# A change to a kernel

A Trainium2 kernel in raw Bass. Each change is traced through the code before it is run; then its result is given, and at the end why.

## The inputs

From the reference program:

~~~python
D_MODEL = 1024
BATCH = 1
SEQ = 256
DEPTH = 2
HEAD_DIM = 64
Q_BLOCK = 128
GLA_HEADS = 4
GLA_DK = 64
GLA_DV = 128
GLA_GATE_RANK = 16
GLA_GATE_TAU = 16.0
GLA_CHUNK = 64
DSA_HEADS = 8
IDX_HEADS = 8
IDX_DIM = 64
DSA_TOPK_MAX = 256
FOX_HEADS = 8
FORGET_BIAS_MEAN = 2.0
DIL_HEADS = 8
DIL_PATTERNS = ((128, 1), (512, 4), (2048, 16))
REL_BUCKETS = 32
REL_MAX_DIST = 2048
REL_HEADS = 8
D_FF = 2816
N_EXPERTS = 8
TOP_K = 2
D_FF_EXPERT = 3584
ALPHA = (2 * DEPTH) ** 0.25
BETA = (8 * DEPTH) ** -0.25
LN_EPS = 1e-5
AB_SPLITS = (GLA_HEADS * GLA_DK, GLA_HEADS * GLA_DK, GLA_HEADS * GLA_DV, GLA_HEADS * GLA_DV, GLA_GATE_RANK,
             DSA_HEADS * HEAD_DIM, DSA_HEADS * HEAD_DIM, DSA_HEADS * HEAD_DIM,
             IDX_HEADS * IDX_DIM, IDX_DIM, IDX_HEADS)
CD_SPLITS = (FOX_HEADS * HEAD_DIM, FOX_HEADS * HEAD_DIM, FOX_HEADS * HEAD_DIM, FOX_HEADS,
             DIL_HEADS * HEAD_DIM, DIL_HEADS * HEAD_DIM, DIL_HEADS * HEAD_DIM)
W_AB = sum(AB_SPLITS)
def setup_inputs(seed=0):
    out = dict(first_inputs(seed))
    for name, value in second_inputs(seed + 1).items():
        if name != "x":
            out[name + "_2"] = value
    return out
def setup_inputs(seed=0):
    import zlib
    import numpy as np
    out = dict(_drawn_inputs(seed))
    spreads = {}
    factors = {'b_gate_a': 4.054,
     'g_norm_a': 8.0,
     'b_forget': 33.664,
     'mix_norm_g_2': 5.167,
     'conv_b_2': 9.813,
     'conv_ln_g_2': 18.81,
     'conv_ln_b_2': 19.562,
     'ffn_norm_g_2': 3.972,
     'final_norm_g_2': 7.738}
    for name, (base, spread) in spreads.items():
        noise = np.random.default_rng([zlib.crc32(name.encode()), seed]).standard_normal(out[name].shape)
        drawn = base * np.exp(spread * noise) if base else spread * noise
        out[name] = jnp.asarray(drawn.astype(out[name].dtype))
    for name, factor in factors.items():
        out[name] = (out[name] * factor).astype(out[name].dtype)
    return out
~~~

## The kernel

This version passes the check below. Parts that the changes do not touch are left out, as marked.

~~~python
import concourse.bass as bass
from concourse import mybir
from contextlib import ExitStack
F32 = mybir.dt.float32
F32R = mybir.dt.float32r
I32 = mybir.dt.int32
U32 = mybir.dt.uint32
ALU = mybir.AluOpType
ACT = mybir.ActivationFunctionType
AX = mybir.AxisListType
P = 128
T = 256
TT = T // P
D = 1024
KT = D // P
H = 8
HD = 64
# ... lines 18 to 27 left out
REL = 384
CONV = 31
# ... lines 30 to 35 left out
NARROW = 168
# ... lines 37 to 45 left out
    return up_unit(c + 1) if c < NCH_M - 1 else L_BODY - 5
SILU_AT = [up_unit(c) + 1 + AHEAD for c in range(NCH_M)]
GATE_AT = [up_unit(c) + 3 + AHEAD for c in range(NCH_M)]
COPY_AT = [turn_unit(c) + AHEAD + (c < NCH_M - 1) for c in range(NCH_M)]
ADDED_AT = [5, 5, 6, 6]
# ... lines 51 to 62 stand in the diff
          mix_norm_g_2, w_in_2, rel_bias_2, conv_w_2, conv_b_2, conv_ln_g_2, conv_ln_b_2, w_out_2,
          ffn_norm_g_2, w_gate_2, w_up_2, w_down_2, final_norm_g_2,
          c_ident, c_cum, c_causal, c_iota, c_onehot, c_rowadd, c_rowsel, out):
    ctx = ExitStack()
    with ctx:
        def sb(name, shape, dt=F32):
            return ctx.enter_context(nc.sbuf_tensor(name, shape, dt))
        def sem(name):
            return ctx.enter_context(nc.semaphore(name))
# ... lines 72 to 76 left out
        xTh = sb("xTh", [P, KT, T], F32R)
        xTl = sb("xTl", [P, KT, T], F32R)
        wnh = sb("wnh", [P, KT * NARROW], F32R)
        wnl = sb("wnl", [P, KT * NARROW], F32R)
        lnw = sb("lnw", [P, 2, D])
        y = sb("y", [P, TT, D])
        ident = sb("ident", [P, P])
        cum = sb("cum", [P, TT, T])
        causal = sb("causal", [P, T])
# ... lines 86 to 88 left out
        bias = sb("bias", [P, H, T])
        bforget = sb("bforget", [8, 1])
        gnorm = sb("gnorm", [P, P])
        cw = sb("cw", [P, 4, 32])
        third_low_at = nc.sbuf_base
        tq = sb("tq", [P, 4, T])
        nr = sb("nr", [P, TT, 512])
        wl3 = nc.alloc_sbuf_tensor_at("wl3", [P, UW], F32R, offset=third_low_at)
        tk = sb("tk", [P, 4, T])
        nv = sb("nv", [P, TT, 512])
        ta = sb("ta", [P, 4, T])
        tb = sb("tb", [P, 4, T])
        nw = sb("nw", [P, TT, 512])
# ... lines 102 to 107 left out
        lg = sb("lg", [P, 2, 512])
        third_at = nc.sbuf_base
        pr = sb("pr", [P, 2, 512])
        pT = sb("pT", [P, 2, 512])
# ... lines 112 to 124 left out
        psum = ctx.enter_context(nc.psum_tensor("psum", [P, 8, 512], F32))
        bank = [psum[:, i, :] for i in range(8)]
        def pair_banks(i, n):
            return psum[:, 2 * (i % 2):2 * (i % 2) + 2, 0:n]
        rel_dram = nc.dram_tensor("rel_scratch", (3, P, H, REL), F32, kind="Internal").ap()
# ... lines 130 to 137 left out
        nvf = nv.rearrange("p t n -> p (t n)")
        gko = nvf[:, 0:768].rearrange("p (c t) -> p c t", c=2)
        wnraw = yf[:, 0:KT * NARROW]
        def early(w):
            return w[:, 0:KT * 152].rearrange("p (k n) -> p k n", k=KT)
# ... lines 143 to 148 stand in the diff
        convg = score.rearrange("p t n -> p (t n)")
        convb = gnat.rearrange("p t n -> p (t n)")
        mixg = lg.rearrange("p a n -> p (a n)")
        hs = tk[:, 0:2, :]
        hn = tk[:, 2:4, :]
        mTh, mTl = (w[:, 0:8 * P].rearrange("p (c f t) -> p c f t", c=2, f=4) for w in (wnh, wnl))
        mh = tk.rearrange("p c t -> p (c t)")[:, 0:FM]
# ... lines 156 to 160 left out
        negmax = small[:, 0:4]
        rsum = small[:, 8:40]
        rinv = small[:, 240:256]
# ... lines 164 to 177 left out
        lf = small[:, 192:208]
# ... lines 179 to 184 left out
        nfT = gnat[0:8, 0, :]
# ... lines 186 to 197 left out
        late_in = sem("late_constants")
        rel_out = sem("rel_rows_out")
        rel_in = [sem(f"rel_bias_in_{i}") for i in range(3)]
# ... lines 201 to 204 left out
        step_done = sem("step_done")
        step_evac = sem("step_copied")
# ... lines 207 to 211 left out
        ls_b = sem("log_sigmoid_ready")
# ... lines 213 to 220 left out
        a_scores = sem("scores_ready")
        a_max = sem("max_ready")
        a_exp = sem("probs_ready")
        a_tr = sem("probs_transposed")
# ... lines 225 to 231 stand in the diff
        x_ready = sem("norm_ready")
        sums_first = sem("sums_first_tile_ready")
        rs_ask = sem("variance_ready")
        rs_got = sem("rstd_ready")
# ... lines 236 to 267 left out
        conv_in = sem("conv_in_ready")
        conv_done = sem("conv_done")
# ... lines 270 to 300 left out
            def at(self, s, n, more=0, rounds=0):
                self.s, self.n, self.more, self.rounds = s, n, more, rounds
        upad = gA[:, :, 0:CONV - 1 + T]
# ... lines 304 to 385 left out
        def _(pe):
            halves = Split()
            steps = [0]
            trs = [0]
            fresh = []
            sums = [0]
            freed = []
            def first_of(ins):
                if freed:
                    ins.then_inc(freed.pop(), 1)
            def split_unit(form):
                u_, loads, i, n = halves.place()
                pe.wait_ge(taken[halves.s][u_], loads)
                w_h, w_l = upper_half[i], lower_half[i]
                if form == "cols":
                    return (w_h.rearrange("p (k n) -> p k n", k=KT), w_l.rearrange("p (k n) -> p k n", k=KT))
                return (w_h.rearrange("p (k n) -> p k n", k=2), w_l.rearrange("p (k n) -> p k n", k=2))
            def split_done():
                freed.append(split_used[halves.s])
            def thirds(o, ws, xs, first, final, turned=False):
                a, b_ = (ws, xs) if not turned else (xs, ws)
                last = pe.matmul(o, a[0], b_[0], start=first, stop=False)
                first_of(last)
                pe.matmul(o, a[0], b_[1], start=False, stop=False)
                return pe.matmul(o, a[1], b_[0], start=False, stop=final)
            def step_bank():
                j = steps[0]
                steps[0] += 1
# ... lines 414 to 423 stand in the diff
                        last = thirds(ps[:, c * T:(c + 1) * T], (h_[:, k, n], l_[:, k, n]), (xTh[:, k, :], xTl[:, k, :]),
# ... lines 425 to 434 stand in the diff
                                      k == 0, k == KT - 1, turned=True)
                last.then_inc(step_done, 1)
                split_done()
            def narrow(part, c0, n):
                ps = step_bank()
                for k in range(KT):
# ... lines 441 to 443 left out
                last.then_inc(step_done, 1)
                pe.wait_ge(step_evac, steps[0])
                ps = step_bank()
                for t in range(TT):
                    last = pe.transpose(ps[:, t * n:(t + 1) * n], nt[0:n, t * P:(t + 1) * P], ident[0:n, 0:n])
                last.then_inc(step_done, 1)
            def transposes(src, n=None, ks=range(KT)):
                for t in range(TT):
                    if n == 0:
                        pe.wait_ge(x_in_sem[t], 16)
                    elif n is not None:
                        pe.wait_ge(x_ready if t else x_half, n)
                    for k in ks:
                        last = pe.transpose(bank[k // 2][:, (k % 2) * T + t * P:(k % 2) * T + (t + 1) * P],
                                            src[:, t, k * P:(k + 1) * P], ident[:, :])
                        first_of(last)
                        if t == 1 and k % 2 == 1:
                            last.then_inc(tr_done, 1)
                fresh.append((trs[0], ks))
                trs[0] += len(ks) // 2
            def need(k):
                if fresh and k % 2 == 0:
                    before, ks = fresh[0]
# ... lines 467 to 469 left out
            def attention(a, q, k, v, between=None, masked=False, forget=False):
                def scores(g):
                    i = g - 8 * a
                    t, hp, n = i // 4, i % 4, P * (i // 4 + 1)
                    if g >= 2:
                        pe.wait_ge(a_max, g - 1)
                    for hh in range(2):
                        rows = slice(HD * hh, HD * hh + HD)
# ... lines 478 to 488 left out
                def turn(g):
                    t = (g - 8 * a) // 4
                    pe.wait_ge(a_exp, g + 1)
                    if g >= 2:
                        pe.wait_ge(a_pT, g - 1)
# ... lines 494 to 499 left out
                    last.then_inc(a_tr, 1)
                def values(g):
                    i = g - 8 * a
                    t, hp = i // 4, i % 4
                    pe.wait_ge(a_pT, g + 1)
                    if hp == 0 and a > 0:
                        pe.wait_ge(a_done, 2 * (a - 1) + t + 1)
# ... lines 507 to 512 left out
                    last.then_inc(a_pv, 1)
                for g in range(8 * a, 8 * a + 10):
                    if g < 8 * a + 8:
                        scores(g)
                    if g == 8 * a + 1 and between is not None:
                        between()
                        pe.wait_ge(step_evac, steps[0])
                    if 8 * a < g <= 8 * a + 8:
# ... lines 521 to 526 stand in the diff
                    h_, l_ = split_unit("rows")
                    for kk, t in ([(kk, t) for kk in range(2) for t in range(TT)] if j < 3 else
                                  [(kk, t) for t in range(TT) for kk in range(2)]):
                        k = 2 * j + kk
                        if t == 0:
                            need(k)
                        m = slice(t * P, (t + 1) * P)
                        for n in range(2):
                            c = slice(n * 512, (n + 1) * 512)
                            last = thirds(bank[4 + 2 * t + n][:, :], (h_[:, kk, c], l_[:, kk, c]),
                                          (xTh[:, k, m], xTl[:, k, m]), k == 0, k == KT - 1, turned=True)
                        if k == KT - 1:
                            last.then_inc(sums_done if t else sums_first, 1)
                    split_done()
                sums[0] += 3 in js
            def up(s, ft, shift=0):
                for w in range(2):
                    h_, l_ = split_unit("cols")
                    for f in range(2):
                        ps = bank[(ft + f) % 4]
# ... lines 547 to 556 left out
            def down(s, c, first, final, shift=0):
                h_, l_ = split_unit("rows")
# ... lines 559 to 612 left out
            for i in range(8):
# ... lines 614 to 618 left out
                for hh in range(2):
                    rows = slice(HD * hh, HD * hh + HD)
# ... lines 621 to 626 left out
            ps = step_bank()
# ... lines 628 to 655 left out
            pe.wait_ge(step_evac, 14)
# ... lines 657 to 664 left out
            def values_projected():
# ... lines 666 to 670 left out
            pe.wait_ge(step_evac, steps[0])
            pe.wait_ge(mask_ready, 1)
            attention(0, tq, tk, nv, values_projected_0, masked=True)
            pe.wait_ge(a_done, 2)
            transposes(u)
            out_projection()
            transposes(x, 1)
# ... lines 678 to 703 stand in the diff
            pe.wait_ge(route_ready, 1)
            ps = step_bank()
            pe.matmul(ps[:, 0:8], cum[:, 0, 0:P], chosen[:, 0:8], start=True, stop=True)
            pe.matmul(ps[:, 8:16], cum[:, 0, P:T], chosen[:, 0:8], start=True, stop=False)
            pe.matmul(ps[:, 8:16], cum[:, 1, P:T], chosen[:, 8:16], start=False, stop=True)
            pe.matmul(ps[0:1, 16:24], ones[:, 0:1], chosen[:, 0:8], start=True, stop=False)
            pe.matmul(ps[0:1, 16:24], ones[:, 0:1], chosen[:, 8:16], start=False, stop=True).then_inc(step_done, 1)
# ... lines 711 to 726 left out
            pe.wait_ge(step_evac, steps[0])
# ... lines 728 to 735 left out
            def expert_up(c, w, j, e):
                if c >= 1 and j == 0:
                    pe.wait_ge(m_gate if w else m_silu, e * NCH_M + c)
                h_, l_ = unit("wide")
# ... lines 740 to 757 left out
            def expert_down(c, e):
                for j in range(2):
                    h_, l_ = unit("rows")
# ... lines 761 to 810 left out
            pe.wait_ge(late_in, 80)
            for i in range(4):
                if i == 0:
                    ps = step_bank()
                last = pe.transpose(ps[:, i * 32:(i + 1) * 32], convw[:, i * P:(i + 1) * P], ident[0:32, 0:32])
            last.then_inc(step_done, 1)
            halves.at(0, LENGTHS[0], trips * L_BODY, trips * (L_BODY // UNITS))
            for _ in range(AHEAD):
                proj_transposed()
            halves.at(1, 0)
            for _ in range(5):
# ... lines 822 to 828 stand in the diff
                    last = pe.transpose(ps[:, c * P:(c + 1) * P], ta[:, c, t * P:(t + 1) * P], ident[:, :])
                last.then_inc(step_done, 1)
            pe.wait_ge(a_done, 8)
            transposes(u, ks=range(4))
            out_projection(range(2))
            pe.wait_ge(conv_out, 2)
            transposes(u, ks=range(4, KT))
# ... lines 836 to 839 left out
        def _(act):
            steps = [0]
            trs = [0]
            chain = [0]
            def link(ins):
                chain[0] += 1
                ins.then_inc(a_chain, 1)
                act.wait_ge(a_chain, chain[0])
            def load(dst, src):
                act.dma_start(dst, src).then_inc(consts_in, 16)
            halves = Split()
            def upper(after=None, count=0):
                u_, loads, i, n = halves.place()
                s_ = halves.s
                act.wait_ge(landed[s_][u_], loads * 16)
                if after is not None:
                    act.wait_ge(after, count)
                elif not isinstance(n, int) or n >= 2:
                    act.wait_ge(split_used[s_], n - 1)
                act.activation(upper_half[i], ring[:, u_, :], ACT.Copy).then_inc(hi_ready[s_], 1)
            def copy_transposed(gs=range(4)):
                for g in gs:
                    trs[0] += 1
                    act.wait_ge(tr_done, trs[0])
                    act.activation(xTh[:, 2 * g:2 * g + 2, :], bank[g].rearrange("p (k t) -> p k t", k=2),
                                   ACT.Copy).then_inc(tr_evac, 1)
# ... lines 866 to 870 left out
            def copy_step(dst, func=ACT.Copy, scale=1.0):
                act.activation(dst, step_out().rearrange("p (k t) -> p k t", k=2), func,
                               scale=scale).then_inc(step_evac, 1)
            def log_sigmoid_parts(ps, z, a):
# ... lines 875 to 878 left out
                act.activation(a, a, ACT.Ln, bias=1.0).then_inc(ls_a, 1)
            def attention(a, between=None):
                def exps(g):
                    t, hp, n = (g - 8 * a) // 4, (g - 8 * a) % 4, P * ((g - 8 * a) // 4 + 1)
                    act.wait_ge(a_max, g + 1)
                    if g >= 2:
                        act.wait_ge(a_tr, g - 1)
                    for hh in range(2):
                        col = (a % 2) * 16 + t * 8 + 2 * hp + hh
                        last = act.activation(pr[:, g % 2, hh * T:hh * T + n], lg[:, g % 2, hh * T:hh * T + n],
                                              ACT.Exp, bias=negmax[:, 2 * (g % 2) + hh:2 * (g % 2) + hh + 1],
                                              accum_out=rsum[:, col:col + 1])
                    last.then_inc(a_exp, 1)
                def copy(g):
                    t = (g - 8 * a) // 4
                    act.wait_ge(a_tr, g + 1)
                    if g >= 2:
                        act.wait_ge(a_pv, g - 1)
                    dst = pT[:, g % 2, :].rearrange("p (h s t) -> p h s t", h=2, s=2)[:, :, 0:t + 1, :]
                    src = bank[6 + g % 2].rearrange("p (h s t) -> p h s t", h=2, s=2)[:, :, 0:t + 1, :]
                    act.activation(dst, src, ACT.Copy).then_inc(a_pT, 1)
                if a >= 2:
                    act.wait_ge(a_done, 2 * (a - 1))
                for g in range(8 * a, 8 * a + 9):
                    if g < 8 * a + 8:
                        exps(g)
                    if g == 8 * a + 1 and between is not None:
# ... lines 906 to 911 stand in the diff
                ft = 2 * c
                for f in range(2):
                    act.wait_ge(up_done[s], ft + f + 1 + shift)
                    if ft + f >= 2:
                        act.wait_ge(gated[s], ft + f - 1 + shift)
                    act.activation(hs[:, f, :], bank[(ft + f) % 4][:, 0:T], ACT.Silu).then_inc(silu_done[s], 1)
                upper()
                for f in range(2):
# ... lines 920 to 922 left out
                    act.activation(hTh[:, c % 2, f, :], hn[:, f, :], ACT.Copy).then_inc(h_high[s], 1)
# ... lines 924 to 980 left out
            for c in range(2):
# ... lines 982 to 984 left out
                for j in range(4):
# ... lines 986 to 989 left out
                    if j > 0:
# ... lines 991 to 993 left out
                        last = act.activation(gko[:, c, o:o + 64 * j], gT[:, c, 0:64 * j], ACT.Exp,
                                              bias=gT[:, c, b_:b_ + 1], scale=-1.0)
# ... lines 996 to 1006 left out
            def copies(*dsts):
                for dst in dsts:
                    copy_step(dst)
                    upper()
# ... lines 1011 to 1013 left out
            upper()
            upper()
            upper()
            upper(sums_done, 1)
            copy_transposed()
            ffn(0)
            copy_transposed()
# ... lines 1021 to 1039 stand in the diff
            copy_transposed()
            act.activation(nt[0:8, :], step_out()[0:8, 0:T], ACT.Copy).then_inc(step_evac, 1)
            act.activation(rl, step_out()[:, 0:16], ACT.Copy).then_inc(step_evac, 1)
            act.wait_ge(gate_ask, 1)
            act.activation(e2[:, 2:4], e2[:, 0:2], ACT.Exp).then_inc(gate_got, 1)
            ps = step_out()
            link(act.activation(slot, ps[:, 0:16], ACT.Copy))
            act.activation(counts[0:1, :], ps[0:1, 16:24], ACT.Copy).then_inc(step_evac, 1)
            def gathered(n):
                for i in range(2):
                    act.wait_ge(xe_done, n * 2 + (i - 1))
                    act.activation(xTh[:, 4 * i:4 * i + 4, 0:P], bank[6 + i].rearrange("p (k t) -> p k t", k=4),
                                   ACT.Copy).then_inc(xe_ready, 1)
            def turned(n):
                act.wait_ge(pt_done, n)
                act.activation(dispT[:, :], bank[6][:, 0:T], ACT.Copy)
                act.activation(slotg[:, :], bank[7][:, 0:1], ACT.Copy).then_inc(pt_ready, 1)
# ... lines 1057 to 1130 left out
        def _(dve):
            chain = [0]
            norms = [0]
            def link(ins):
                chain[0] += 1
                ins.then_inc(v_chain, 1)
                dve.wait_ge(v_chain, chain[0])
# ... lines 1138 to 1145 left out
            def lower():
                u_, _, i, n = halves.place()
                s_ = halves.s
                dve.wait_ge(hi_ready[s_], n + 1)
                dve.tensor_tensor(lower_half[i], ring[:, u_, :], upper_half[i].bitcast(F32), ALU.subtract)\
                   .then_inc(taken[s_][u_], 1)
            trs = [0]
            def lower_transposed(gs=range(4)):
                for g in gs:
                    trs[0] += 1
                    dve.wait_ge(tr_evac, trs[0])
                    k = slice(2 * g, 2 * g + 2)
                    dve.tensor_tensor(xTl[:, k, :], bank[g].rearrange("p (k t) -> p k t", k=2),
                                      xTh[:, k, :].bitcast(F32), ALU.subtract).then_inc(tr_low, 1)
# ... lines 1160 to 1206 left out
            def rms_norm(dst, n_sq, signals, *sums):
# ... lines 1208 to 1219 left out
                for t in range(TT):
                    dve.wait_ge(rs_got, asked[t])
                    dve.scalar_tensor_tensor(dst[:, t, :], x[:, t, :], rstd[:, t:t + 1], w,
                                             ALU.mult, ALU.mult).then_inc(signals[t], 1)
            def pairs(ap, n):
                return ap.rearrange("p (h s) -> p h s", h=2)[:, :, 0:n]
            def attention(a, add, v_off, between=None, taps=0):
                for g in range(8 * a, 8 * a + 8):
                    if g == 8 * a + 2 and between is not None:
                        between()
                    t, hp, n = (g - 8 * a) // 4, (g - 8 * a) % 4, P * ((g - 8 * a) // 4 + 1)
                    dve.wait_ge(a_scores, g + 1)
                    if g >= 2:
                        dve.wait_ge(a_exp, g - 1)
                    link(dve.tensor_tensor(pairs(lg[:, g % 2, :], n), pair_banks(g, n),
                                           add(hp, T - n), ALU.add))
                    dve.tensor_reduce(negmax[:, 2 * (g % 2):2 * (g % 2) + 2], pairs(lg[:, g % 2, :], n),
                                      AX.X, ALU.max, negate=True).then_inc(a_max, 1)
                    for _ in range(taps):
                        next_tap()
                for t in range(TT):
                    dve.wait_ge(a_pv, 8 * a + 4 * (t + 1))
                    r0 = (a % 2) * 16 + t * 8
                    link(dve.reciprocal(rinv[:, t * 8:t * 8 + 8], rsum[:, r0:r0 + 8]))
                    dve.tensor_tensor(u[:, t, v_off:v_off + 512].rearrange("p (h d) -> p h d", h=8),
# ... lines 1245 to 1250 stand in the diff
                for _ in range(before):
                    lower()
                ft = 2 * c
                for f in range(2):
# ... lines 1255 to 1288 left out
            for i in range(8):
                t, hp, n = i // 4, i % 4, P * (i // 4 + 1)
# ... lines 1291 to 1354 left out
            def two_units():
                lower()
                lower()
            two_units()
            dve.wait_ge(rel_in[0], 16)
# ... lines 1360 to 1363 left out
            layer_norm(y, sums_done, 1)
            lower_transposed()
            lower()
            ffn(0)
            layer_norm(y, down_done[0], NCH_D)
            lower_transposed()
# ... lines 1370 to 1382 stand in the diff
            lower()
            dve.wait_ge(step_evac, STEPS_ROUTER)
            tiles = [slice(8 * t, 8 * t + 8) for t in range(TT)]
            def both(step):
                for t, s8 in enumerate(tiles):
# ... lines 1388 to 1391 left out
            dve.tensor_tensor(e2[:, 0:2], best[:, 1:16:8], best[:, 0:16:8], ALU.subtract).then_inc(gate_ask, 1)
# ... lines 1393 to 1395 left out
            dve.tensor_tensor(chosen, oh1, oh2, ALU.add).then_inc(route_ready, 1)
# ... lines 1397 to 1407 left out
            dve.wait_ge(step_evac, STEPS_ROUTER + 1)
# ... lines 1409 to 1451 left out
            def expert_out(n):
                dve.tensor_scalar(y[:, 0, 512:1024], bank[5][:, :], slotg[:, 0:1], None, ALU.mult).then_inc(ye_ready, 1)
            assert halves.n == LENGTHS[0] + AHEAD
            with dve.Fori(0, trips) as e:
# ... lines 1456 to 1458 left out
                for p in range(AHEAD, L_BODY + AHEAD):
# ... lines 1460 to 1472 left out
                    lower()
            dve.wait_ge(unit_used, trips * L_BODY + 1)
            expert_out(trips)
            for i in range(4):
                scatter_add(trips, i)
            halves.at(1, 0)
# ... lines 1479 to 1495 stand in the diff
                        last = dve.scalar_tensor_tensor(ta[:, c, :], upad[:, c, j:j + T], cw[:, c, j:j + 1], ta[:, c, :],
                                                        ALU.mult, ALU.add)
                link(last)
            while taps[0] < CONV - 16:
# ... lines 1500 to 1502 left out
            dve.wait_ge(rel_in[2], 16)
            attention(3, relative(), 0, two_units, taps=2)
            assert taps[0] == CONV
            dve.nop().then_inc(conv_done, 1)
            lower_transposed(range(2))
            dve.wait_ge(step_evac, STEPS_CONV)
            dve.wait_ge(late_in, 80)
            moments(lambda t: nr[:, t, :], range(TT), 512)
            for t in range(TT):
                link(dve.scalar_tensor_tensor(nr[:, t, :], nr[:, t, :], mv[:, 2 * t:2 * t + 1], convg,
                                              ALU.subtract, ALU.mult))
                dve.scalar_tensor_tensor(nr[:, t, :], nr[:, t, :], rstd[:, t:t + 1], convb,
                                         ALU.mult, ALU.add).then_inc(conv_n, 1)
# ... lines 1516 to 1525 left out
        def _(pool):
# ... lines 1527 to 1531 left out
            def bias_table(i):
                src = bass.AP(rel_dram.tensor, i * P * H * REL + P - 1, [[H * REL - 1, P], [REL, H], [1, T]])
# ... lines 1534 to 1544 left out
            def lower(s_, n):
                halves.at(s_, n)
                u_, _, i, n = halves.place()
                pool.wait_ge(hi_ready[s_], n + 1)
                pool.tensor_tensor(lower_half[i], ring[:, u_, :], upper_half[i].bitcast(F32), ALU.subtract)\
                    .then_inc(taken[s_][u_], 1)
            def link(ins):
                chain[0] += 1
                ins.then_inc(g_chain, 1)
                pool.wait_ge(g_chain, chain[0])
# ... lines 1555 to 1557 left out
            for i in range(3):
                pool.wait_ge(step_evac, 7 + i)
                pool.dma_start(rel_dram[i].rearrange("t h j -> h t j"),
                               relrow[:, i, :].unsqueeze(1).broadcast_to([H, P, REL])).then_inc(rel_out, 16)
# ... lines 1562 to 1565 left out
            pool.wait_ge(a_done, 2)
# ... lines 1567 to 1570 left out
            pool.dma_start(rowsel[:, :, :], c_rowsel).then_inc(late_in, 16)
# ... lines 1572 to 1574 left out
            pool.wait_ge(a_done, 6)
            bias_table(2)
            pool.wait_ge(late_in, 16)
            pool.dma_start(convw[0:31, :], conv_w_2[0]).then_inc(late_in, 16)
            pool.dma_start(convw[31:32, :], conv_b_2).then_inc(late_in, 16)
            pool.dma_start(convg[:, :], conv_ln_g_2.broadcast_to([P, 512])).then_inc(late_in, 16)
            pool.dma_start(convb[:, :], conv_ln_b_2.broadcast_to([P, 512])).then_inc(late_in, 16)
            lower(0, LENGTHS[0])
            rstd_tiles()
            weights(3, (ln_g[1, 1:2, :], ln_b[1, 1:2, :]))
            pool.dma_start(mixg, mix_norm_g_2.broadcast_to([P, D])).then_inc(ln_in, 16)
# ... lines 1586 to 1604 stand in the diff
            weights(6, (final_norm_g_2.rearrange("(a d) -> a d", a=1),))
            rstd_tiles()
def constants():
    import numpy as np
    t = np.arange(T)
    cum = (t[:, None] <= t[None, :]).astype(np.float32).reshape(TT, P, T).transpose(1, 0, 2)
# ... lines 1611 to 1621 left out
    rowsel = np.zeros((8, 8, P), np.float32)
    for h in range(8):
        rowsel[h, h] = 1
# ... lines 1625 to 1651 left out
~~~

## The check

Each version is built for the chip and then run in the instruction-level simulator with its race detector on. The run must end, and the outputs must be finite and agree with the reference within bounds. A version can fail by a data race, a semaphore race, a deadlock, NaN or inf, wrong values, a read of memory that it has not written, or a refusal by the build. The simulator fills memory that was never written with NaN and refuses most reads of bytes that still belong to an earlier tile.

## Change 1, to the kernel above

~~~diff
--- before.py
+++ after.py
@@ -51,12 +51,22 @@
 TURNED_AT = 9
 DISPATCH_AT = 16
 GATHERED_AT = up_unit(NCH_M - 1) + 4 + AHEAD
+CD_SCORES = [0, 1, 2, 3, 4, 5, 6, 7, 10, 11, 12, 13, 16, 16, 17, 18]
+CD_TURNED = [2, 3, 4, 5, 6, 7, 8, 9, 12, 13, 14, 15, 17, 18, 19, 20]
+CD_VALUES = [3, 4, 5, 6, 7, 8, 9, 10, 13, 14, 15, 16, 18, 19, 20, 21]
+CD_OUT_TURNED = [9, 15, 20, 22]
+CD_FIRST = 16
+def at(places, gap):
+    return [s for s, p in enumerate(places) if p == gap]
+def step_of(g):
+    t = g // 2 % 2
+    return g // 4, t, 2 * (g // 4 % 2) + g % 2, P * (t + 1)
 AB = dict(qa=0, ka=256, va=512, ra=1024, ga=1536, qb=1552, kb=2064, vb=2576, qi=3088, ki=3600, wi=3664)
 CD = dict(qc=0, kc=512, vc=1024, fc=1536, qd=1544, kd=2056, vd=2568)
 B2 = dict(q=0, k=512, v=1024, a=1536, g=2048)
 AB_ORDER = [AB["qi"], AB["qi"] + 256, AB["qa"], AB["ka"], AB["va"], AB["va"] + 256, AB["ra"], AB["ra"] + 256,
             AB["qb"], AB["qb"] + 256, AB["kb"], AB["kb"] + 256, AB["vb"], AB["vb"] + 256]
-CD_ORDER = [CD[n] + 256 * i for n in ("qc", "kc", "vc", "qd", "kd", "vd") for i in range(2)]
+CD_ORDER = [CD[n + h] + 256 * i for h in "cd" for i in range(2) for n in "qkv"]
 B2_ORDER = [B2[n] + 256 * i for n in ("a", "g", "q", "k", "v") for i in range(2)]
 def build(nc, x_in, ln_g, ln_b, rel_table, w_in_ab, w_gate_a, b_gate_a, g_norm_a, w_out_ab, w_in_cd,
           b_forget, w_out_cd, w1_dense, w3_dense, w2_dense, w_router, w1_moe, w3_moe, w2_moe,
@@ -143,6 +153,7 @@
         def later(w):
             return w[:, KT * 152:KT * NARROW].rearrange("p (k n) -> p k n", k=KT)
         hTh, hTl = (w[:, 0:4 * T].rearrange("p (c f t) -> p c f t", c=2, f=2) for w in (wnh, wnl))
+        uTh, uTl = (w[:, 0:4 * T].rearrange("p (k t) -> p k t", k=4) for w in (wnh, wnl))
         gaf = gA.rearrange("p h n -> p (h n)")
         rowsel = gaf[0:8, 0:8 * P].rearrange("p (h t) -> p h t", h=8)
         convw = gT.rearrange("p c t -> p (c t)")[0:32, :]
@@ -225,7 +236,9 @@
         a_pT = sem("probs_copied")
         a_pv = sem("probs_used")
         a_done = sem("heads_normed")
-        mix_done = sem("mixer_out_ready")
+        o_turned = sem("mixer_out_transposed")
+        o_high = sem("mixer_out_upper")
+        o_low = sem("mixer_out_lower")
         sums_done = sem("sums_ready")
         sums_evac = sem("sums_copied")
         x_half = sem("norm_first_tile_ready")
@@ -414,10 +427,12 @@
                 if j >= 2:
                     pe.wait_ge(step_evac, j - 1)
                 return bank[6 + j % 2]
-            def proj_transposed():
+            def proj_transposed(middle=None):
                 ps = step_bank()
                 h_, l_ = split_unit("cols")
                 for c in range(2):
+                    if c == 1 and middle is not None:
+                        middle()
                     n = slice(c * P, (c + 1) * P)
                     for k in range(KT):
                         need(k)
@@ -425,10 +440,12 @@
                                       k == 0, k == KT - 1)
                 last.then_inc(step_done, 1)
                 split_done()
-            def proj_natural():
+            def proj_natural(middle=None):
                 ps = step_bank()
                 h_, l_ = split_unit("cols")
                 for t in range(TT):
+                    if t == 1 and middle is not None:
+                        middle()
                     m = slice(t * P, (t + 1) * P)
                     for k in range(KT):
                         last = thirds(ps[:, t * 256:(t + 1) * 256], (h_[:, k, :], l_[:, k, :]), (xTh[:, k, m], xTl[:, k, m]),
@@ -521,6 +538,72 @@
                         turn(g - 1)
                     if g >= 8 * a + 2:
                         values(g - 2)
+            projected = {}
+            def group_scores(g, q, k, forget=False):
+                G, t, hp, n = step_of(g)
+                if g % 4 == 0:
+                    pe.wait_ge(step_evac, projected["k", G])
+                if g >= 2:
+                    pe.wait_ge(a_max, g - 1)
+                for hh in range(2):
+                    rows = slice(HD * hh, HD * hh + HD)
+                    o = bank[g % 2][:, hh * T:hh * T + n]
+                    last = pe.matmul(o, q[rows, hp, t * P:(t + 1) * P], k[rows, hp, 0:n], start=True, stop=not forget)
+                    first_of(last)
+                    if forget:
+                        last = pe.matmul(o, rowsel[:, 2 * hp + hh, :], nfT[:, 0:n], start=False, stop=True)
+                last.then_inc(a_scores, 1)
+            def group_turn(g, to, before):
+                G, t, hp, n = step_of(g)
+                pe.wait_ge(a_exp, g + 1)
+                pe.wait_ge(a_pT, before)
+                for hh in range(2):
+                    for s in range(t + 1):
+                        last = pe.transpose(to[:, (2 * hh + s) * P:(2 * hh + s + 1) * P],
+                                            pr[:, g % 2, hh * T + s * P:hh * T + (s + 1) * P], ident[:, :])
+                        first_of(last)
+                last.then_inc(a_tr, 1)
+            def group_values(g, v, to):
+                G, t, hp, n = step_of(g)
+                pe.wait_ge(a_pT, g + 1)
+                if g % 4 == 0:
+                    pe.wait_ge(step_evac, projected["v", G])
+                    pe.wait_ge(a_done, G - 1)
+                for hh in range(2):
+                    h = 2 * hp + hh
+                    o = t * 256 + (2 * (g % 2) + hh) * HD
+                    for s in range(t + 1):
+                        last = pe.matmul(to[:, o:o + HD], pT[:, g % 2, (2 * hh + s) * P:(2 * hh + s + 1) * P],
+                                         v[:, s, h * HD:(h + 1) * HD], start=(s == 0), stop=(s == t))
+                        first_of(last)
+                last.then_inc(a_pv, 1)
+            def turn_out(j, to, groups, scored):
+                pe.wait_ge(a_done, groups)
+                pe.wait_ge(a_max, scored)
+                for kk in range(2):
+                    for t in range(TT):
+                        last = pe.transpose(to[:, kk * T + t * P:kk * T + (t + 1) * P],
+                                            u[:, t, (2 * j + kk) * P:(2 * j + kk + 1) * P], ident[:, :])
+                        first_of(last)
+                last.then_inc(o_turned, 1)
+            def out_unit(j, turned, middle=None):
+                h_, l_ = split_unit("rows")
+                pe.wait_ge(o_low, turned)
+                for i, (kk, t) in enumerate([(kk, t) for kk in range(2) for t in range(TT)] if j < 3 else
+                                            [(kk, t) for t in range(TT) for kk in range(2)]):
+                    if i == 2 and middle is not None:
+                        middle()
+                    k = 2 * j + kk
+                    m = slice(t * P, (t + 1) * P)
+                    xs = (uTh[:, k, m], uTl[:, k, m]) if k < 4 else (xTh[:, k, m], xTl[:, k, m])
+                    for n in range(2):
+                        c = slice(n * 512, (n + 1) * 512)
+                        last = thirds(bank[4 + 2 * t + n][:, :], (h_[:, kk, c], l_[:, kk, c]), xs,
+                                      k == 0, k == KT - 1, turned=True)
+                    if k == KT - 1:
+                        last.then_inc(sums_done if t else sums_first, 1)
+                split_done()
+                sums[0] += j == 3
             def out_projection(js=range(4)):
                 pe.wait_ge(step_evac, steps[0])
                 for j in js:
@@ -678,26 +761,49 @@
             ffn(0)
             transposes(x, 2)
             narrow(later, 0, 8)
-            for _ in range(4):
-                proj_transposed()
-            for _ in range(2):
-                proj_natural()
-            pe.wait_ge(ls_b, 2)
-            ps = step_bank()
-            for t in range(TT):
-                last = pe.matmul(ps[0:8, 0:T], lf[:, t * 8:(t + 1) * 8], cum[:, t, :], start=(t == 0), stop=(t == 1))
-                if t == 0:
-                    first_of(last)
-            last.then_inc(step_done, 1)
-            for _ in range(4):
-                proj_transposed()
+            def cd_gap(i):
+                for s in at(CD_SCORES, i):
+                    if s == 9:
+                        pe.wait_ge(o_low, 1)
+                    if s == 12:
+                        pe.wait_ge(o_low, 2)
+                    if s < 8:
+                        group_scores(CD_FIRST + s, tq, tk, forget=True)
+                    else:
+                        group_scores(CD_FIRST + s, ta, tb)
+                for s in at(CD_TURNED, i):
+                    g = CD_FIRST + s
+                    group_turn(g, bank[2] if s >= 12 else bank[2 + s % 2], g if s >= 13 else g - 1)
+                for s in at(CD_VALUES, i):
+                    group_values(CD_FIRST + s, nv if s < 8 else nw, bank[(4, 5, 4, 3)[s // 4]])
+                for j in at(CD_OUT_TURNED, i):
+                    turn_out(j, bank[(1, 0, 0, 1)[j]], 2 + j + 1, CD_FIRST + (8, 11, 15, 16)[j])
+            for w in range(12):
+                middle = (lambda: cd_gap(2 * w - 6)) if w >= 3 else None
+                if w % 3 < 2:
+                    proj_transposed(middle)
+                else:
+                    proj_natural(middle)
+                if w % 3 > 0:
+                    projected["kv"[w % 3 - 1], CD_FIRST // 4 + w // 3] = steps[0]
+                if w >= 3:
+                    cd_gap(2 * w - 5)
+                if w == 2:
+                    pe.wait_ge(ls_b, 2)
+                    ps = step_bank()
+                    for t in range(TT):
+                        last = pe.matmul(ps[0:8, 0:T], lf[:, t * 8:(t + 1) * 8], cum[:, t, :], start=(t == 0), stop=(t == 1))
+                        if t == 0:
+                            first_of(last)
+                    last.then_inc(step_done, 1)
+                    pe.wait_ge(step_evac, steps[0])
+                    pe.wait_ge(late_in, 16)
             pe.wait_ge(step_evac, steps[0])
-            pe.wait_ge(late_in, 16)
-            attention(1, tq, tk, nv, values_projected, forget=True)
-            attention(2, ta, tb, nw)
-            pe.wait_ge(a_done, 6)
-            transposes(u)
-            out_projection()
+            pe.wait_ge(a_done, 5)
+            for j in range(4):
+                out_unit(j, j + 1, (lambda: cd_gap(18 + 2 * j)) if j < 3 else None)
+                if j < 3:
+                    cd_gap(19 + 2 * j)
             transposes(x, 3)
             pe.wait_ge(sums_evac, sums[0])
             narrow(later, 8, 8)
@@ -822,7 +928,7 @@
                 proj_transposed()
             pe.wait_ge(step_evac, steps[0])
             attention(3, tq, tk, nv, values_projected)
-            pe.wait_ge(conv_done, 2)
+            pe.wait_ge(conv_done, 1)
             for t in range(TT):
                 ps = step_bank()
                 for c in range(4):
@@ -906,6 +1012,27 @@
                         between()
                     if g > 8 * a:
                         copy(g - 1)
+            def group_exps(g):
+                G, t, hp, n = step_of(g)
+                act.wait_ge(a_max, g + 1)
+                act.wait_ge(a_tr, g - 1)
+                for hh in range(2):
+                    col = G % 4 * 8 + t * 4 + 2 * (g % 2) + hh
+                    last = act.activation(pr[:, g % 2, hh * T:hh * T + n], lg[:, g % 2, hh * T:hh * T + n],
+                                          ACT.Exp, bias=negmax[:, 2 * (g % 2) + hh:2 * (g % 2) + hh + 1],
+                                          accum_out=rsum[:, col:col + 1])
+                last.then_inc(a_exp, 1)
+            def group_copy(g, of):
+                t = step_of(g)[1]
+                act.wait_ge(a_tr, g + 1)
+                act.wait_ge(a_pv, g - 1)
+                dst = pT[:, g % 2, :].rearrange("p (h s t) -> p h s t", h=2, s=2)[:, :, 0:t + 1, :]
+                src = of.rearrange("p (h s t) -> p h s t", h=2, s=2)[:, :, 0:t + 1, :]
+                act.activation(dst, src, ACT.Copy).then_inc(a_pT, 1)
+            def out_upper(j, of, turned):
+                act.wait_ge(o_turned, turned)
+                dst = uTh[:, 2 * j:2 * j + 2, :] if j < 2 else xTh[:, 2 * j:2 * j + 2, :]
+                act.activation(dst, of.rearrange("p (k t) -> p k t", k=2), ACT.Copy).then_inc(o_high, 1)
             def silus(s, c, before, shift=0):
                 for _ in range(before):
                     upper()
@@ -1021,19 +1148,34 @@
             act.wait_ge(consts_in, CONSTS)
             act.activation(nt[0:8, :], step_out()[0:8, 0:T], ACT.Identity, bias=bforget[:, 0:1]).then_inc(step_evac, 1)
             log_sigmoid_parts(step_out()[:, 0:16], flz, fla)
-            for q, k, v in ((tq, tk, nv), (ta, tb, nw)):
-                for i in range(2):
+            def cd_gap(i):
+                for s in at(CD_TURNED, i):
+                    group_copy(CD_FIRST + s, bank[2] if s >= 12 else bank[2 + s % 2])
+                for s in at(CD_SCORES, i):
+                    group_exps(CD_FIRST + s)
+                for j in at(CD_OUT_TURNED, i):
+                    out_upper(j, bank[(1, 0, 0, 1)[j]], j + 1)
+            for w in range(12):
+                q, k, v = ((tq, tk, nv), (ta, tb, nw))[w // 6]
+                i = w // 3 % 2
+                if w >= 3:
+                    cd_gap(2 * w - 6)
+                if w % 3 == 0:
                     copy_step(q[:, 2 * i:2 * i + 2, :], scale=HD ** -0.5)
-                    upper()
-                copies(k[:, 0:2, :], k[:, 2:4, :])
-                if q is tq:
-                    copies(v[:, :, 0:256], v[:, :, 256:512])
+                elif w % 3 == 1:
+                    copy_step(k[:, 2 * i:2 * i + 2, :])
+                else:
+                    copy_step(v[:, :, 256 * i:256 * i + 256])
+                upper()
+                if w == 2:
                     act.activation(nfT, step_out()[0:8, 0:T], ACT.Copy, scale=-1.0).then_inc(step_evac, 1)
-            attention(1, lambda: copies(nw[:, :, 0:256], nw[:, :, 256:512]))
-            attention(2)
-            copy_transposed()
-            upper()
-            upper()
+                if w >= 3:
+                    cd_gap(2 * w - 5)
+            for j in range(2):
+                cd_gap(18 + 2 * j)
+                upper()
+                cd_gap(19 + 2 * j)
+            cd_gap(22)
             upper()
             upper(a_done, 6)
             upper(sums_done, 2)
@@ -1245,6 +1387,27 @@
                                       bank[4 + t].rearrange("p (h d) -> p h d", h=8),
                                       rinv[:, t * 8:t * 8 + 8].unsqueeze(2).broadcast_to([P, 8, HD]),
                                       ALU.mult).then_inc(a_done, 1)
+            def group_add(g, add):
+                G, t, hp, n = step_of(g)
+                dve.wait_ge(a_scores, g + 1)
+                dve.wait_ge(a_exp, g - 1)
+                link(dve.tensor_tensor(pairs(lg[:, g % 2, :], n), pairs(bank[g % 2], n), add(hp, T - n), ALU.add))
+                dve.tensor_reduce(negmax[:, 2 * (g % 2):2 * (g % 2) + 2], pairs(lg[:, g % 2, :], n),
+                                  AX.X, ALU.max, negate=True).then_inc(a_max, 1)
+            def group_normed(G, c0, of):
+                dve.wait_ge(a_pv, 4 * G + 4)
+                r = rinv[:, G % 2 * 8:G % 2 * 8 + 8]
+                link(dve.reciprocal(r, rsum[:, G % 4 * 8:G % 4 * 8 + 8]))
+                dve.tensor_tensor(u[:, :, c0:c0 + 256].rearrange("p t (h d) -> p t h d", h=4),
+                                  of.rearrange("p (t h d) -> p t h d", t=2, h=4),
+                                  r.rearrange("p (t h) -> p t h", t=2).unsqueeze(3).broadcast_to([P, TT, 4, HD]),
+                                  ALU.mult).then_inc(a_done, 1)
+            def out_lower(j, of, turned):
+                dve.wait_ge(o_high, turned)
+                k = slice(2 * j, 2 * j + 2)
+                high, low = (uTh, uTl) if j < 2 else (xTh, xTl)
+                dve.tensor_tensor(low[:, k, :], of.rearrange("p (k t) -> p k t", k=2),
+                                  high[:, k, :].bitcast(F32), ALU.subtract).then_inc(o_low, 1)
             def relative():
                 return lambda hp, lo: bias[:, 2 * hp:2 * hp + 2, lo:T]
             def gates(s, c, before, shift=0):
@@ -1370,13 +1533,28 @@
             for _ in range(3):
                 lower()
             log_sigmoid(flz, fla, lf, 2)
-            for _ in range(8):
+            def causally(hp, lo):
+                return causal[:, lo:T].unsqueeze(1).broadcast_to([P, 2, T - lo])
+            def cd_gap(i):
+                for s in at(CD_SCORES, i):
+                    if s == 8:
+                        dve.wait_ge(rel_in[1], 16)
+                    group_add(CD_FIRST + s, causally if s < 8 else relative())
+                for s in at(CD_VALUES, i):
+                    if s % 4 == 3:
+                        group_normed(CD_FIRST // 4 + s // 4, 256 * (s // 4), bank[(4, 5, 4, 3)[s // 4]])
+                for j in at(CD_OUT_TURNED, i):
+                    out_lower(j, bank[(1, 0, 0, 1)[j]], j + 1)
+            lower()
+            for w in range(3, 12):
+                cd_gap(2 * w - 6)
+                cd_gap(2 * w - 5)
                 lower()
-            attention(1, lambda hp, lo: causal[:, lo:T].unsqueeze(1).broadcast_to([P, 2, T - lo]), 0, two_units)
-            dve.wait_ge(rel_in[1], 16)
-            attention(2, relative(), 512)
-            lower_transposed()
-            two_units()
+            for j in range(2):
+                cd_gap(18 + 2 * j)
+                cd_gap(19 + 2 * j)
+                lower()
+            cd_gap(22)
             halves.skip()
             layer_norm(y, sums_done, 2)
             lower_transposed()
@@ -1479,17 +1657,17 @@
             dve.wait_ge(sc_added, trips * 4 + 4)
             layer_norm(u)
             rms_norm(u, 0, (x_half, x_ready))
-            dve.memset(upad[:, 0:3, 0:CONV - 1], 0.0)
+            dve.memset(upad[:, 0:4, 0:CONV - 1], 0.0)
             lower_transposed()
             for _ in range(2):
                 lower()
             dve.wait_ge(conv_in, 1)
-            link(dve.tensor_tensor(upad[:, 0:3, CONV - 1:], ta[:, 0:3, :], tb[:, 0:3, :], ALU.mult))
+            link(dve.tensor_tensor(upad[:, 0:4, CONV - 1:], ta[:, 0:4, :], tb[:, 0:4, :], ALU.mult))
             taps = [0]
             def next_tap():
                 j = taps[0]
                 taps[0] += 1
-                for c in range(3):
+                for c in range(4):
                     if j == 0:
                         last = dve.tensor_scalar(ta[:, c, :], upad[:, c, 0:T], cw[:, c, 0:1], cw[:, c, 31:32], ALU.mult, ALU.add)
                     else:
@@ -1586,19 +1764,6 @@
             rstd_tiles()
             rstd_tiles()
             weights(5, (ffn_norm_g_2,))
-            product = nw[:, 0, 0:T]
-            pool.memset(upad[:, 3, 0:CONV - 1], 0.0)
-            pool.wait_ge(conv_in, 1)
-            link(pool.tensor_tensor(upad[:, 3, CONV - 1:], ta[:, 3, :], tb[:, 3, :], ALU.mult))
-            for j in range(CONV):
-                factor = cw[:, 3, j:j + 1].broadcast_to([P, T])
-                if j == 0:
-                    link(pool.tensor_tensor(ta[:, 3, :], upad[:, 3, 0:T], factor, ALU.mult))
-                    link(pool.tensor_tensor(ta[:, 3, :], ta[:, 3, :], cw[:, 3, 31:32].broadcast_to([P, T]), ALU.add))
-                else:
-                    link(pool.tensor_tensor(product, upad[:, 3, j:j + T], factor, ALU.mult))
-                    link(pool.tensor_tensor(ta[:, 3, :], ta[:, 3, :], product, ALU.add))
-            pool.nop().then_inc(conv_done, 1)
             rstd_of(2)
             lower(1, 11)
             rstd_tiles()
~~~

### Trace

1. Hunks in order.
- Tables `CD_SCORES`, `CD_TURNED`, `CD_VALUES`, `CD_OUT_TURNED`, `CD_FIRST = 16`, helpers `at` and `step_of`; `CD_ORDER` regrouped as q, k, v per half.
- `uTh`, `uTl`: views of `wnh`, `wnl`, 1024 columns each.
- Semaphore `mix_done` replaced by `o_turned`, `o_high`, `o_low`.
- PE: `middle` callbacks in the two projections; `group_scores`, `group_turn`, `group_values`, `turn_out`, `out_unit` on banks 0 to 5 and, for outputs, 4 to 7.
- PE: `attention(1)` and `attention(2)` replaced by interleaved `cd_gap` calls; `conv_done` wait 2 becomes 1.
- ACT: `group_exps`, `group_copy`, `out_upper`, and the matching schedule.
- DVE: `group_add`, `group_normed`, `out_lower`, and the matching schedule; the convolution covers 4 channel groups instead of 3.
- Pool: its share of the convolution and its `conv_done` increment are removed.

2. Weight order. `[CD[n + h] + 256 * i for h in "cd" for i in range(2) for n in "qkv"]` gives qc, kc, vc, qc+256, kc+256, vc+256, then the d set: 12 units. PE takes transposed, transposed, natural for w%3 = 0, 1, 2. ACT copies into q, k, v with `i = w // 3 % 2`. These agree, and every key such as `"qc"` exists in `CD`.

3. Trips w = 0, 1, 2 before any gap. PE issues three projections, then the cumulative matmul after `ls_b` 2. ACT issues q, k, v copies each followed by `upper()`, and for w == 2 the `nfT` copy from the next `step_out()`. The step order is the same on both engines. DVE runs three lowers, `log_sigmoid`, then one `lower()`, four in all, which covers the router-side unit and these three. `pe.wait_ge(late_in, 16)` is met by the Pool load of `rowsel`, which follows `a_done` 2. No stop is found here. The destination `tk[:, 0:2]` was `hs`, written by ACT and consumed in `ffn(0)`, whose sums fed the norm that preceded these projections, so that overlap closes.

4. Counts left by the earlier attention. `attention(0, ...)` runs g = 0..7. DVE does `dve.wait_ge(a_scores, g + 1)` and one `.then_inc(a_max, 1)` per g. PE does one `a_scores`, `a_tr` and `a_pv` increment per g, ACT one `a_exp` and `a_pT`. The tail on DVE increments `a_done` twice. Thus a_scores = a_max = a_exp = a_tr = a_pT = a_pv = 8 and a_done = 2 on entry to the CD part.

5. Could a left-out block, such as the `for i in range(8)` loops before it, have raised these counts by another 8? The before-version tests this. Its `attention(1)` used g = 8..15 with `act.wait_ge(a_max, g + 1)`, that is 9 for its first step. Its `attention(0)` used 1 for its first. If eight extra increments had come earlier, those waits would pass before the data existed, and the version that passes would race. The retained `attention(3)` starts at g = 24, which is 8 + 16 steps. So the 16 CD steps must occupy 8..23, and the base for them is 8.

6. First gap with the printed base. At w = 3, `middle` is `cd_gap(0)`. `at(CD_SCORES, 0)` is [0], so PE calls `group_scores(16, tq, tk, forget=True)`. `step_of(16)` gives G = 4, t = 0, hp = 0, n = 128. The dictionary lookup `projected["k", 4]` succeeds, since the key was stored as `CD_FIRST // 4 + w // 3` = 4 at w = 1. Then `if g >= 2: pe.wait_ge(a_max, g - 1)` asks for a_max >= 15. The value is 8.

7. Who could raise a_max from 8 to 15? Only DVE's reduce in `attention` or `group_add`. DVE after its fourth `lower()` enters `cd_gap(0)` and calls `group_add(16, causally)`, whose first line is `dve.wait_ge(a_scores, g + 1)`, 17. a_scores is 8, and its next increment is the one PE issues after the wait of step 6. ACT at w = 3 runs `cd_gap(0)` with `group_exps(16)`: `act.wait_ge(a_max, 17)`. PE and DVE wait on each other, and ACT waits on DVE. Pool's printed code increments none of the a_* semaphores, and it later waits for `a_done` 6 itself.

8. Is there a second, independent check on the base? `group_values` for the first group would ask `pe.wait_ge(a_done, G - 1)`, with G = 4 that is 3, while a_done is 2. Its next increment comes from `group_normed(4, ...)`, behind `a_pv` >= 20, when at most 12 exist. `turn_out(0, ..., 3, 24)` demands a_max 24 where 8 + 8 = 16 have occurred by gap 9. Meanwhile the literal `2 + j + 1` in `turn_out` and `pe.wait_ge(a_done, 5)` fit four groups numbered from G = 2. The two numberings contradict each other, and only a base of 8 agrees with the others.

9. Remaining places, briefly.
- Column slots: `G % 4 * 8` gives 0, 8, 16, 24 for G = 4..7 and remains inside `rsum`.
- Banks: scores use 0 and 1, turned probabilities use 2 and 3, values use 4, 5, 4, 3, projections use 6 and 7. The last group's bank 3 is why s >= 12 turns through bank 2 only. Apart from the first projections, none of this is reached.
- Convolution: DVE's `next_tap` handles c in range(4) and the memset covers 0:4, so the group dropped from Pool has an owner. One `conv_done` increment remains and PE waits for 1.
- `uTh` spans 1024 of the 1344 columns of `wnh`, in bounds; the columns used by `later` begin at 1216, outside it.

10. Could another kind of failure come earlier? The new accesses before the stop are copies into `tq`, `tk`, `nv` and `nfT`, examined in step 3, and no unordered pair appears in the printed lines. Operands of the group functions resemble those in use: `group_add` has one PSUM input and one SBUF input, which the Trainium skill's PSUM page allows for VectorE (at most one tensor input from PSUM). The build has no printed reason to refuse.

11. Weighing. The unmet wait in step 6 holds on every schedule, since counts do not depend on timing. The a_done mismatch in step 8 would be met later. The forecast is a hang at the first CD score step: PE at a_max >= 15, DVE at a_scores >= 17, ACT at a_max >= 17, all with 8.

Verdict before the run: it deadlocks (chance of passing: 2 in 100).

### Result

The version deadlocked.

~~~text
DeadlockException: Deadlock detected!
simulate(): machine quiescent with 40 timeline(s) still parked — deadlock:
  core 0 I-185: parked on SemWait { wait: SyncWait { sync_type: semaphore, id: 114, ant_name: Some("unit2_taken_0"), wait_mode: sem_ge_imm, wait_value: Some(10), wait_reg: None }, receive_overhead_ns: 0 }
  core 0 I-2756: parked on SemWait { wait: SyncWait { sync_type: semaphore, id: 163, ant_name: Some("max_ready"), wait_mode: sem_ge_imm, wait_value: Some(15), wait_reg: None }, receive_overhead_ns: 29 }
  core 0 I-6191: parked on SemWait { wait: SyncWait { sync_type: semaphore, id: 163, ant_name: Some("max_ready"), wait_mode: sem_ge_imm, w
~~~

## Trying a fix

Steps 6 to 8 found this fault. `CD_FIRST = 16` makes the first PE score wait ask `max_ready` for 15 while it stands at 8; I-2756 shows that 15. The `unit2_taken_0` wait for 10 on I-185 is likely downstream. The message is cut within I-6191. A repair must set the base to 8.

~~~diff
--- before.py
+++ after.py
@@ -56,5 +56,5 @@
 CD_VALUES = [3, 4, 5, 6, 7, 8, 9, 10, 13, 14, 15, 16, 18, 19, 20, 21]
 CD_OUT_TURNED = [9, 15, 20, 22]
-CD_FIRST = 16
+CD_FIRST = 8
 def at(places, gap):
     return [s for s, p in enumerate(places) if p == gap]
~~~

The 16 CD steps become 8 to 23 and the groups 2 to 5, so `a_done` runs from 3 to 6, as `turn_out`, the literal wait for 5 and `attention(3)` need. `projected` and `group_normed` derive their group from the same base. The head parity is unchanged, and `rsum` slots 16, 24, 0, 8 stay inside. The risk is a race in the newly reached schedule, in the reuse of `uTh`, banks or `u`; the printed waits cover the bank turns. Chance of passing: 86 in 100.

The patched version failed with a data race.

~~~text
PsumBankConflict: PSUM bank conflict (core 0): PE WRITE(psum) and the earlier PE WRITE(psum) both use PSUM bank 0, partitions 0-31, and nothing orders them: the earlier instruction is PE instruction #2553 and engine PE is only synchronized with PE instructions through #2528. PSUM collision: two Tensor Engine matmuls from different row tiles (stationary operands at SBUF partitions 0 and 64, tiling mode 64x128) write the same PSUM bank quadrant (partitions 0-127 and 0-127) without ordering. The PE array runs different row tiles of one tiling mode concurrently; on trn2 this is NRT error 1004 (PSUM_COLLISION) at 4 or more fp32 columns per matmul and silently wrong sums at 1-2 columns. Order the two with a semaphore wait, or put them on different banks. (neuron-cc's scheduler fences such pairs, in a pass concourse does not run; Tile serializes the accesses to each PSUM bank.)
[cut]
~~~

### A second try, on top of the first

The first fault is gone: the score steps now run, and a race that the deadlock hid shows. `group_scores` writes both heads of a step to `bank[g % 2]`, with stationary rows at 0 for hh = 0 and at 64 for hh = 1. Nothing waits between them, so the two row tiles collide in bank 0, as the message says. DVE's old `attention` reads its scores through `pair_banks`, two banks a step. Banks 2 to 7 are in use, so a wait is needed. `a_scores` can carry it with two increments a step: hh = 0 ends at 2g - 7, the step at 2g - 6, step 23 at 40. DVE's waits must follow, and `attention(3)` counts from 41, that is g + 17. Without `forget`, splitting the first head's columns keeps the `first_of` increment and this one on separate instructions.

~~~diff
--- before.py
+++ after.py
@@ -549,9 +549,15 @@
                     rows = slice(HD * hh, HD * hh + HD)
                     o = bank[g % 2][:, hh * T:hh * T + n]
-                    last = pe.matmul(o, q[rows, hp, t * P:(t + 1) * P], k[rows, hp, 0:n], start=True, stop=not forget)
-                    first_of(last)
+                    lo = 0 if forget or hh else n // 2
+                    if hh:
+                        pe.wait_ge(a_scores, 2 * g - CD_FIRST + 1)
+                    if lo:
+                        first_of(pe.matmul(o[:, 0:lo], q[rows, hp, t * P:(t + 1) * P], k[rows, hp, 0:lo], start=True, stop=True))
+                    last = pe.matmul(o[:, lo:n], q[rows, hp, t * P:(t + 1) * P], k[rows, hp, lo:n], start=True, stop=not forget)
+                    if not lo:
+                        first_of(last)
                     if forget:
                         last = pe.matmul(o, rowsel[:, 2 * hp + hh, :], nfT[:, 0:n], start=False, stop=True)
-                last.then_inc(a_scores, 1)
+                    last.then_inc(a_scores, 1)
             def group_turn(g, to, before):
                 G, t, hp, n = step_of(g)
@@ -1371,5 +1377,5 @@
                         between()
                     t, hp, n = (g - 8 * a) // 4, (g - 8 * a) % 4, P * ((g - 8 * a) // 4 + 1)
-                    dve.wait_ge(a_scores, g + 1)
+                    dve.wait_ge(a_scores, g + 1 + (16 if a == 3 else 0))
                     if g >= 2:
                         dve.wait_ge(a_exp, g - 1)
@@ -1390,5 +1396,5 @@
             def group_add(g, add):
                 G, t, hp, n = step_of(g)
-                dve.wait_ge(a_scores, g + 1)
+                dve.wait_ge(a_scores, 2 * g - CD_FIRST + 2)
                 dve.wait_ge(a_exp, g - 1)
                 link(dve.tensor_tensor(pairs(lg[:, g % 2, :], n), pairs(bank[g % 2], n), add(hp, T - n), ALU.add))
~~~

The second head's matmul now starts only after the first head's last increment, so the two row tiles no longer overlap. The next step on that bank already waits for `a_max`, behind both heads. The split overwrites disjoint columns and accumulates nothing, so the cleared bits do no harm. The main risks are a left-out wait on `a_scores`, whose count would be off by up to 16, and a further race in the `uTh` or bank schedule behind this one. Chance of passing: 77 in 100.

The patched version passed the check.

The run confirms the base of 8 and the wait between the heads; the patched version was not run on a chip. It cures both faults and gives up overlap of a step's two heads. The first forecast's "the printed waits cover the bank turns" missed that pair. "so a wait is needed" holds between heads only in a shared bank: one head per bank 0 and 1 is another way. It needs a wait on `a_max` for the previous step, and the waits around `turn_out`, which writes those banks too, must be set anew. The changed counts, the column split and the wait were tested together, so none is proven alone.

## Why change 1 failed

A wait above what its increments can reach never ends; the rule comes from the code. Before the change, `attention(1)` and `attention(2)` numbered their steps 8 to 23, straight after those of `attention(0)`. A chip would hang too, since the counts depend on no simulator rule.

The second fault has its own rule. The Trainium skill's PSUM page says that different row tiles may not write one PSUM bank at the same time, and that software must order them. Queue order on PE is not enough. Head operands that start at partitions 0 and 64 are such row tiles. A bank for each head, as DVE's `pair_banks` read shows, protected the old attention.

The trace in hindsight. The forecast was right. Steps 5 to 7 decided it.

Step 3 is false: "four in all, which covers the router-side unit and these three". PE's stopped wait lies inside the w = 3 projection and after its `split_unit`, so the w = 3 unit had already been lowered, while DVE can pass no more than its fourth `lower()`: these calls reach at least the w = 3 unit. The router-side unit was a guess.

Step 5 leaned on left-out loops but closed them by the passing waits, and the runs settle that the base is 8. Step 9 gave the scores banks 0 and 1, and step 10 found "no unordered pair" before the stop; neither looked at the two heads that share a bank, which the first try then met. Step 8's mismatch, 3 against `a_done` 2, goes with `CD_FIRST = 8` in the patched version.

To carry over. When steps that share cumulative semaphores get a new numbering constant, count the increments already made and compare them with the first wait. When scores of two heads from different partition halves are moved, check that their row tiles do not write one PSUM bank without a wait between them.
